# A change to a kernel

A Trainium2 kernel in Tile. Each change is traced through the code before it is run; then its result is given, and at the end why.

## The inputs

From the reference program:

~~~python
D_MODEL = 2048
BATCH = 1
SEQ = 256
DEPTH = 1
N_META = 16
EPS = 1e-6
HEAD_DIM = 64
N_Q_HEADS = 16
N_KV_HEADS = 2
GROUP = N_Q_HEADS // N_KV_HEADS
WINDOW = 128
BLOCK = 128
Q_DIM = N_Q_HEADS * HEAD_DIM
KV_DIM = N_KV_HEADS * HEAD_DIM
LRU_WIDTH = 1024
LRU_BLOCKS = 16
LRU_BW = LRU_WIDTH // LRU_BLOCKS
CONV_W = 4
LRU_C = 8.0
IN_DIM = Q_DIM + 2 * KV_DIM + 2 * LRU_WIDTH
MIX_DIM = Q_DIM + LRU_WIDTH
PEER_HEADS = 8
N_KEYS = 128
N_EXPERTS = N_KEYS * N_KEYS
PEER_TOPK = 16
PEER_DK = 256
PEER_DK_HALF = PEER_DK // 2
PEER_CHUNK = 128
kernel_name = "hymba_swa_rglru_peer_block"
_drawn_inputs = setup_inputs
def setup_inputs(seed: int = 0) -> dict:
    key = jax.random.key(seed)
    ks = jax.random.split(key, 24)
    f32 = jnp.float32
    def nrm(k, shape, scale):
        return jax.random.normal(k, shape, f32) * scale
    def gain(k, shape):
        return 1.0 + 0.02 * jax.random.normal(k, shape, f32)
    u_a = jax.random.uniform(ks[10], (DEPTH, LRU_WIDTH), f32, 0.9, 0.999)
    sig_l = u_a ** (1.0 / LRU_C)
    lru_lambda = jnp.log(sig_l) - jnp.log1p(-sig_l)
    return {
        "x": jax.random.normal(ks[0], (BATCH, SEQ, D_MODEL), f32),
        "meta_tokens": nrm(ks[1], (N_META, D_MODEL), 1.0),
        "norm_mix_g": gain(ks[2], (DEPTH, D_MODEL)),
        "w_in": nrm(ks[3], (DEPTH, D_MODEL, IN_DIM), D_MODEL ** -0.5),
        "b_in": nrm(ks[4], (DEPTH, IN_DIM), 0.02),
        "sinks": nrm(ks[5], (DEPTH, N_Q_HEADS), 0.5),
        "conv_w": nrm(ks[6], (DEPTH, CONV_W, LRU_WIDTH), CONV_W ** -0.5),
        "conv_b": nrm(ks[7], (DEPTH, LRU_WIDTH), 0.02),
        "w_r": nrm(ks[8], (DEPTH, LRU_BLOCKS, LRU_BW, LRU_BW), LRU_BW ** -0.5),
        "b_r": nrm(ks[9], (DEPTH, LRU_BLOCKS, LRU_BW), 0.02),
        "w_i": nrm(ks[11], (DEPTH, LRU_BLOCKS, LRU_BW, LRU_BW), LRU_BW ** -0.5),
        "b_i": nrm(ks[12], (DEPTH, LRU_BLOCKS, LRU_BW), 0.02),
        "lru_lambda": lru_lambda,
        "gn_attn_g": gain(ks[13], (DEPTH, Q_DIM)),
        "gn_lru_g": gain(ks[14], (DEPTH, LRU_WIDTH)),
        "w_out": nrm(ks[15], (DEPTH, MIX_DIM, D_MODEL), MIX_DIM ** -0.5),
        "norm_ffn_g": gain(ks[16], (DEPTH, D_MODEL)),
        "peer_wq": nrm(ks[17], (DEPTH, D_MODEL, PEER_HEADS * PEER_DK), D_MODEL ** -0.5),
        "peer_sub_keys": nrm(ks[18], (DEPTH, PEER_HEADS, 2, N_KEYS, PEER_DK_HALF), PEER_DK_HALF ** -0.5),
        "peer_u": nrm(ks[19], (DEPTH, N_EXPERTS, D_MODEL), D_MODEL ** -0.5),
        "peer_v": nrm(ks[20], (DEPTH, N_EXPERTS, D_MODEL), 0.5),
        "final_norm_g": gain(ks[21], (D_MODEL,)),
    }
def setup_inputs(seed=0):
    import zlib
    import numpy as np
    out = dict(_drawn_inputs(seed))
    spreads = {}
    factors = {'sinks': 7.096, 'b_r': 5.897, 'b_i': 4.55, 'final_norm_g': 2.764}
    for name, (base, spread) in spreads.items():
        noise = np.random.default_rng([zlib.crc32(name.encode()), seed]).standard_normal(out[name].shape)
        drawn = base * np.exp(spread * noise) if base else spread * noise
        out[name] = __import__('jax').numpy.asarray(drawn.astype(out[name].dtype))
    for name, factor in factors.items():
        out[name] = (out[name] * factor).astype(out[name].dtype)
    return out
~~~

## The kernel

This version passes the check below. Parts that the changes do not touch are left out, as marked.

~~~python
from contextlib import ExitStack
import concourse.bass as bass
import concourse.tile as tile
# ... lines 4 to 11 stand in the diff
ALU = mybir.AluOpType
AX = mybir.AxisListType
PSUM = bass.MemoryType.PSUM
DRAM = bass.MemoryType.DRAM
D = 2048
KD = 16
NM = 16
S = 256
T = NM + S
EPS = 1e-6
NEG = -1e30
LOW = -3.0e38
# ... lines 24 to 37 stand in the diff
GM = 41
RB = 3
PUMP = 1200.0
@with_exitstack
def trunk_kernel(ctx, tc, hT_d, par_d, sink_d, fg_d, win_d, wr_d, wi_d, wout_d, wq_d, sk_d, u_d, v_d, out_d):
    nc = tc.nc
    V, SC, PE, GP = nc.vector, nc.scalar, nc.tensor, nc.gpsimd
    cst = ctx.enter_context(tc.tile_pool(name="cst", bufs=1))
# ... lines 46 to 52 stand in the diff
    ident = cst.tile([128, 128], F32, name="ident")
    iota = cst.tile([128, 128], F32, name="iota")
    ones = cst.tile([128, 128], F32, name="ones")
    epsc = cst.tile([128, 1], F32, name="epsc")
    c8 = cst.tile([128, 8], F32, name="c8")
    rs2c = cst.tile([128, 2], F32, name="rs2c")
    sinks = cst.tile([128, 16], F32, name="sinks")
    prow = cst.tile([128, 1], F32, name="prow")
    def pcol(base, i):
        return par[:, base + i:base + i + 1]
    def bcast(ap, shape):
        return ap.to_broadcast(shape)
    items = []
    later = {}
    box = {}
    def add(src, fn):
        items.append((src, fn))
        return len(items) - 1
    def at(slot, fn):
        later.setdefault(slot, []).append(fn)
    def load(src):
        raw = st.tile([128, 1024], F32, tag="raw", name="raw", bufs=RB)
        nc.sync.dma_start(raw, src)
        return raw
    def split(raw):
        out = []
        for i in range(2):
            r = raw[:, 512 * i:512 * i + 512]
            hi = st.tile([128, 512], F32R, tag="hi", name="hi")
            box["hi"] = SC.activation(hi, r, AF.Copy)
            lo = st.tile([128, 512], F32R, tag="lo", name="lo")
            box["lo"] = V.tensor_tensor(lo, r, hi.bitcast(F32), ALU.subtract)
            out.append((hi, lo))
        return out
    def mm_half(acc, parts, xh, xl, k0, first, last):
        for k in range(8):
            hi, lo = parts[k // 4]
            c = slice(128 * (k % 4), 128 * (k % 4) + 128)
            PE.matmul(acc, hi[:, c], xh[:, k0 + k, :], start=first and k == 0, stop=False)
            PE.matmul(acc, hi[:, c], xl[:, k0 + k, :], start=False, stop=False)
            PE.matmul(acc, lo[:, c], xh[:, k0 + k, :], start=False, stop=last and k == 7)
    def mm_pair(acc, parts, x, k0, first, last):
        for k in range(8):
            hi, lo = parts[k // 4]
# ... lines 97 to 101 left out
    def aux_tile():
        return ps.tile([128, 512], F32, tag="aux", name="aux", bufs=4)
    def add_block(w_blk, xs, n, post):
        mine = {}
        def first(parts):
# ... lines 107 to 115 left out
    def add_pair(w_blk, x_of, post):
        mine = {}
        def first(parts):
# ... lines 119 to 133 left out
    f1 = f1x.enter_context(tc.tile_pool(name="f1", bufs=1))
# ... lines 135 to 148 left out
    zt = f1.tile([128, 128], F32, name="zt")
# ... lines 150 to 164 left out
    def start_up():
        GP.memset(epsc, EPS)
        warm = f1.tile([128, 1], F32, name="warm")
# ... lines 168 to 179 left out
    def consts():
        GP.memset(ones, 1.0)
        make_identity(nc, ident)
        GP.iota(iota, pattern=[[1, 128]], base=0, channel_multiplier=0, allow_small_or_imprecise_dtypes=True)
        GP.iota(prow, pattern=[[0, 1]], base=0, channel_multiplier=1, allow_small_or_imprecise_dtypes=True)
        GP.memset(zt, 0.0)
        GP.dma_start(sinks, bass.AP(tensor=sink_d.tensor, offset=sink_d.offset, ap=[[0, 128], [1, 16]]))
# ... lines 187 to 194 left out
        GP.affine_select(out=vmask[:, :64], in_=vmask[:, :64], pattern=[[0, 64]],
                         compare_op=ALU.is_ge, fill=0.0, base=NM - 1, channel_multiplier=-1)
        GP.affine_select(out=vmask[:, 64:], in_=vmask[:, 64:], pattern=[[0, 64]],
                         compare_op=ALU.is_ge, fill=0.0, base=-NM, channel_multiplier=1)
        GP.memset(masks, 0.0)
        GP.affine_select(out=masks[:, NM:NM + 128], in_=masks[:, NM:NM + 128], pattern=[[1, 128]],
                         compare_op=ALU.is_ge, fill=NEG, base=-1, channel_multiplier=-1)
        GP.affine_select(out=masks[:, NM + 128:], in_=masks[:, NM + 128:], pattern=[[-1, 128]],
                         compare_op=ALU.is_ge, fill=NEG, base=0, channel_multiplier=1)
# ... lines 204 to 220 left out
    def decay_():
# ... lines 222 to 225 left out
        SC.activation(sp[1], sp[1], AF.Exp, scale=-1.0)
# ... lines 227 to 231 left out
        for d in (13, 11, 9, 7, 5, 3, 1):
            V.tensor_tensor(sp[3], sp[3], sp[2], ALU.mult)
            V.tensor_scalar(sp[3], sp[3], 1.0 / d, None, ALU.add)
        V.tensor_tensor(sp[3], sp[3], sp[1], ALU.mult)
        V.scalar_tensor_tensor(sp[3], sp[3], 2.0, sp[0], ALU.mult, ALU.add)
        V.tensor_scalar(c8, sp[3], -8.0, None, ALU.mult)
    def evict(acc, b, lo_t, dst, func=AF.Identity):
        n = T - lo_t
        tm = f0.tile([128, T], F32, tag="evt", name="evt", bufs=2)
        V.tensor_tensor(tm[:, :n], acc, rstd1[:, lo_t:], ALU.mult)
        SC.activation(dst, tm[:, :n], func, bias=pcol(BIN, b))
    def xb_post(b):
        def post(acc):
            if b == 0:
                at(NS1 + 1, lambda: conv(acc, b))
# ... lines 247 to 249 left out
    def conv(acc, b):
# ... lines 251 to 253 left out
        V.tensor_scalar(c, x[:, 0:T], pcol(CW, b), pcol(CB, b), ALU.mult, ALU.add)
        for tap in range(1, 4):
            V.scalar_tensor_tensor(c, x[:, tap:tap + T], pcol(CW, tap * 8 + b), c, ALU.mult, ALU.add)
    def lru_gates(b):
        for i, (dst, bb) in enumerate(((tR, BR), (tI, BI))):
            p = aux_tile()
            PE.matmul(p[:, :T], bd[:, i, b, :], tC[:, b, :], start=True, stop=True)
            box["sig"] = SC.activation(dst[:, b, :], p[:, :T], AF.Sigmoid, bias=pcol(bb, b))
        V.tensor_tensor(tC[:, b, :], tI[:, b, :], tC[:, b, :], ALU.mult)
    def lru_decay(b):
        with tc.issue_after(box["sig"].ins):
            SC.activation(tA[:, b, :], tR[:, b, :], AF.Exp, scale=c8[:, b:b + 1])
            box["tanh"] = SC.activation(tR[:, b, :], tR[:, b, :], AF.Tanh, scale=c8[:, b:b + 1])
        SC.activation(tI[:, b, :], tA[:, b, :], AF.Square)
        V.scalar_tensor_tensor(tR[:, b, :], tI[:, b, :], 1.0, tR[:, b, :], ALU.add, ALU.mult)
    def lru_mult(b):
        with tc.issue_after(box.get("exp", box["tanh"]).ins):
            box["sqrt"] = SC.activation(tR[:, b:b + 2, :], tR[:, b:b + 2, :], AF.Sqrt, scale=-1.0)
    def lru_scan(b):
# ... lines 273 to 280 stand in the diff
        v2 = f1.tile([128, 2, NM], F32, name="v2")
        V.tensor_copy(v2, bcast(vT[:, None, 0:NM], [128, 2, NM]))
        PE.transpose(p[:2 * NM, :128], v2.rearrange("p e k -> p (e k)"), ident)
        V.tensor_tensor(vm, p[:2 * NM, :128], vmask, ALU.mult)
        for c in range(2):
            o, n = CH[c + 1]
            p = aux_tile()
            PE.transpose(p[:n, :128], vT[:, o:o + n], ident)
            for e in range(2):
                V.tensor_copy(vz[:n, c, e, 64 * e:64 * e + 64], p[:n, 64 * e:64 * e + 64])
    qTs = {}
# ... lines 292 to 294 left out
    def q_post(j):
        def post(acc):
            qTs[j] = f1.tile([128, S], F32, tag="q", name="q", bufs=3)
            evict(acc, QB + j, NM, qTs[j])
        return post
    def scores(j, tb):
# ... lines 301 to 303 left out
        s = f1.tile([128, 2, T + 1], F32, tag="s", name="s", bufs=3)
        nm = f1.tile([128, 4], F32, tag="nm", name="nm", bufs=3)
        for e in range(2):
            p = aux_tile()
            PE.matmul(p[:, :nk], q[64 * e:64 * e + 64, tb * 128:tb * 128 + 128],
                      kT[64 * e:64 * e + 64, :nk], start=True, stop=True)
            V.scalar_tensor_tensor(s[:, e, :nk], p[:, :nk], 0.125, mk[:, :nk], ALU.mult, ALU.add)
        GP.tensor_copy(s[:, :, nk:nk + 1], sinks[:, 2 * j:2 * j + 2].rearrange("p (e o) -> p e o", o=1))
        V.tensor_reduce(out=nm[:, 0:2], in_=s[:, :, :nk + 1], axis=AX.X, op=ALU.max, negate=True)
        with tc.issue_after(box.get("sqrt", box["sig"]).ins):
            for e in range(2):
                box["exp"] = SC.activation(s[:, e, :nk + 1], s[:, e, :nk + 1], AF.Exp, bias=nm[:, e:e + 1], accum_out=nm[:, 2 + e:3 + e])
        V.reciprocal(nm[:, 2:4], nm[:, 2:4])
        for e in range(2):
            V.tensor_scalar(s[:, e, :nk], s[:, e, :nk], nm[:, 2 + e:3 + e], None, ALU.mult)
# ... lines 319 to 347 left out
        if id(ss) not in seen:
# ... lines 349 to 392 left out
        at(SQ, lambda b=b: lru_mult(b))
    for j in range(8):
        s_ = add_block(win_d[QB + j], xt_src, S, q_post(j))
        for tb in range(2):
# ... lines 397 to 405 left out
    def out_first(n):
        def fn(parts):
            if n == 0:
                f0x.close()
                box["f3x"] = ExitStack()
                box["f3"] = box["f3x"].enter_context(tc.tile_pool(name="f3", bufs=2))
                box["xr"] = [f2.tile([128, KD, S], F32R, tag=t, name=f"xr{t}") for t in ("t1", "t2")]
                box["h2T"] = hT[:, :, NM:]
            accs[n] = acc_tile()[:, :S]
            mm_half(accs[n], parts, box["mAh"], mAl, 0, True, True)
            h = box["h2T"][:, n, :]
            V.tensor_tensor(h, accs.pop(n), h, ALU.add)
        return fn
    def out_second(n):
        def fn(parts):
            acc = acc_tile()[:, :S]
            xrh, xrl = box["xr"]
            h2T = box["h2T"]
            mm_half(acc, parts, mLh, mLl, 0, True, True)
            hl = box["f3"].tile([128, S], F32, tag="hl", name="hl")
            V.tensor_tensor(hl, acc, rsL, ALU.mult)
            V.tensor_tensor(h2T[:, n, :], h2T[:, n, :], hl, ALU.add)
            SC.activation(xrh[:, n, :], h2T[:, n, :], AF.Copy, scale=pcol(G2, n))
            V.scalar_tensor_tensor(xrl[:, n, :], h2T[:, n, :], pcol(G2, n), xrh[:, n, :].bitcast(F32), ALU.mult, ALU.subtract)
            if n == 0:
                SC.activation(ss2, h2T[:, n, :], AF.Square)
            else:
                sq = box["f3"].tile([128, S], F32, tag="sq2", name="sq2")
                SC.activation(sq, h2T[:, n, :], AF.Square)
                V.tensor_tensor(ss2, ss2, sq, ALU.add)
            if n % 4 == 3:
                GP.dma_start(h2_d[:, n - 3:n + 1, :], h2T[:, n - 3:n + 1, :])
        return fn
    at(s_ + 2, lambda: rstd_row(ssL, S, 1024, rsL, f1))
    for n in range(NLEAD):
        add(wout_d[n, 1], out_first(n))
    for n in range(NLEAD):
        add(wout_d[n, 0], out_second(n))
    for n in range(NLEAD, KD):
        add(wout_d[n, 1], out_first(n))
        add(wout_d[n, 0], out_second(n))
    def open_wq():
        box["f3x"].close()
        f1x.close()
        xx = box["xx"] = ExitStack()
        xpool = box["xpool"] = xx.enter_context(tc.tile_pool(name="xpool", bufs=1, side="right"))
        box["x"] = xpool.tile([128, KD, 2, S], F32R, tag="xc", name="xc")
# ... lines 453 to 458 stand in the diff
        box["top"] = rp.tile([128, 2, 16, 16], F32, name="top")
        box["tix"] = rp.tile([128, 2, 16, 16], U32, name="tix")
        box["f4x"] = ExitStack()
        f4 = box["f4"] = box["f4x"].enter_context(tc.tile_pool(name="f4", bufs=2))
        box["sk"] = f4.tile([128, 16, NKEY], F32, name="skT", bufs=1)
        GP.dma_start(box["sk"], sk_d)
    def norm2():
        rstd_row(ss2, S, D, rstd2, box["f4"])
        p = aux_tile()
        for tb in range(2):
            PE.matmul(p[:, tb:tb + 1], ss2[:, tb * 128:tb * 128 + 128], ones[:, 0:1], start=True, stop=True)
        SC.activation(rs2c, p[:, 0:2], AF.Sqrt, bias=epsc, scale=1.0 / D)
        V.reciprocal(rs2c, rs2c)
    def xnorm(k):
        tm = box["f4"].tile([128, S], F32, tag="xn", name="xn")
        xh, xl = box["x"][:, :, 0, :], box["x"][:, :, 1, :]
        with tc.issue_after(box["lo"].ins):
            V.scalar_tensor_tensor(tm, box["h2T"][:, k, :], pcol(G2, k), rstd2, ALU.mult, ALU.mult)
        SC.activation(xh[:, k, :], tm, AF.Copy)
        V.tensor_tensor(xl[:, k, :], tm, xh[:, k, :].bitcast(F32), ALU.subtract)
    def top_scores(tb, hp):
        s = box["s"][:, tb, hp, :]
        for r in range(2):
            m = box["top"][:, tb, hp, 8 * r:8 * r + 8]
            V.max(out=m, in_=s)
            V.max_index(out=box["tix"][:, tb, hp, 8 * r:8 * r + 8], in_max=m, in_values=s)
            if r == 0:
                V.match_replace(out=s, in_to_replace=m, in_values=s, imm_value=LOW)
    def key_scores(hp):
        q = box.pop(("q", hp))
        p = aux_tile()
        for tb in range(2):
            PE.matmul(p[:, tb * 128:tb * 128 + 128], q[:, tb * 128:tb * 128 + 128], box["sk"][:, hp, :], start=True, stop=True)
        SC.activation(box["s"][:, :, hp, :], p[:, :256].rearrange("p (b k) -> p b k", k=128), AF.Copy)
        for tb in range(2):
            box["tops"].append((tb, hp))
    def wq_post(hp):
        def post(acc):
            q = box["f4"].tile([128, S], F32, tag="q", name="q")
            SC.activation(q, acc, AF.Copy)
            box["q", hp] = q
        return post
    box["tops"] = []
    def do_top():
        if box["tops"]:
            with tc.issue_after(box["lo"].ins):
                top_scores(*box["tops"].pop(0))
    xr_src = lambda: box["xr"]
    wq0 = len(items)
    at(wq0 - 1, open_wq)
    at(wq0, norm2)
    for hp in range(16):
        s_ = add_block(wq_d[hp], xr_src, S, wq_post(hp))
# ... lines 512 to 523 stand in the diff
        best = rp.tile([128, NH, 16], F32, name="best")
# ... lines 525 to 533 stand in the diff
            yield 400
            for src, dst in ((top[:, tb], cand), (ixf, ecan)):
                sv = src.rearrange("p (h q) k -> p h q k", q=2)
                a_, b_ = sv[:, :, 0, :], sv[:, :, 1, :]
                for a in range(8):
                    nb = NBS[a]
                    V.tensor_tensor(dst[:, :, OFFS[a]:OFFS[a] + nb], b_[:, :, 0:nb],
                                    bcast(a_[:, :, a:a + 1], [128, NH, nb]), ALU.add)
                V.tensor_tensor(dst[:, :, 42:50], a_[:, :, 8:16], bcast(b_[:, :, 0:1], [128, NH, 8]), ALU.add)
                yield 1000
            for h in range(NH):
# ... lines 545 to 550 left out
                        V.match_replace(out=c, in_to_replace=m, in_values=c, imm_value=LOW)
                yield 600
            V.tensor_copy(posf, pos)
            for h in range(NH):
                V.tensor_tensor(eq, bcast(iota[:, None, 0:NCAND], [128, 16, NCAND]),
                                bcast(posf[:, h, :, None], [128, 16, NCAND]), ALU.is_equal)
                yield 900
                V.tensor_tensor(eq, eq, bcast(ecan[:, h, None, :], [128, 16, NCAND]), ALU.mult)
                yield 900
                V.tensor_reduce(out=es[:, h, :], in_=eq, axis=AX.X, op=ALU.add)
                yield 900
# ... lines 562 to 614 stand in the diff
    at(a0, open_a)
    for c in range(NKEY):
        s_ = add_pair(u_d[c], x_src, a_post(c))
        at(s_ - 1, lambda: pump(PUMP))
        at(s_, lambda: pump(PUMP))
    def close_a():
# ... lines 621 to 708 stand in the diff
        SC.activation(zz[:, 5:6], zz[:, 4:5], AF.Sqrt, bias=epsc, scale=1.0 / D)
        V.reciprocal(zz[:, 6:7], zz[:, 5:6])
    def output(tb, q, pool=False, queue=None):
        r = box["zz", tb][:, 6:7]
        ot = slot_out(tb, q)
        g = box["fin"][:, q, :]
        if pool:
            SC.activation(ot, box["o"][tb][q], AF.Copy, scale=r)
            GP.tensor_tensor(ot, ot, g, ALU.mult)
        else:
# ... lines 719 to 738 stand in the diff
    nxt = split(raw0[0])
    for k in range(2, 8):
        xg(k)
    consts()
    for i, (src, fn) in enumerate(items):
        box["i"] = i
        cur = nxt
        if i == 0:
            for k in range(8, KD):
                xg(k)
            nxt = split(raw0[1])
        elif i + 1 < len(items):
            nxt = split(load(items[i + 1][0]))
# ... lines 752 to 760 stand in the diff
            peer_u, peer_v, final_norm_g):
    import numpy as np
    c = np.ascontiguousarray
    h = np.concatenate([meta_tokens, x[0]], axis=0)
    hT = c(h.T.reshape(KD, 128, T).transpose(1, 0, 2))
    order = [hh for j in range(8) for hh in (j, j + 8)]
    q0, k0, v0, x0, g0 = 0, 1024, 1152, 1280, 2304
    cols = np.concatenate([np.arange(x0, x0 + 1024), np.arange(k0, k0 + 128), np.arange(v0, v0 + 128)]
                          + [np.arange(64 * hh, 64 * hh + 64) for hh in order]
                          + [np.arange(g0, g0 + 1024)])
    qperm = np.concatenate([np.arange(64 * hh, 64 * hh + 64) for hh in order])
    def blocks(w):
        n = w.shape[1] // 128
        return c(w.reshape(2, 8, 128, n, 128).transpose(3, 0, 2, 1, 4)).reshape(n, 2, 128, 1024)
    def colsT(a):
        return a.reshape(-1, 128).T
    par = c(np.concatenate([
        colsT(norm_mix_g[0]), colsT(norm_ffn_g[0]), colsT(conv_w[0].reshape(-1)), colsT(conv_b[0]),
        colsT(b_r[0].reshape(-1)), colsT(b_i[0].reshape(-1)), colsT(lru_lambda[0]),
        colsT(gn_lru_g[0]), colsT(gn_attn_g[0][qperm]), colsT(b_in[0][cols])], axis=1))
    win = blocks(w_in[0][:, cols])
    rows = np.concatenate([1024 + np.arange(1024), qperm])
    wout = blocks(w_out[0][rows])
# ... lines 784 to 790 stand in the diff
        "wout": wout, "wq": wq, "sk": sk, "u": u, "v": v,
    }
def kernel(**inputs):
    import numpy as np
    import concourse.bacc as bacc
    from concourse.bass_utils import run_bass_kernel_spmd
    arrays = _layout(**{k: np.asarray(v) for k, v in inputs.items()})
    nc = bacc.Bacc("TRN2", target_bir_lowering=False, num_devices=1)
    aps = [nc.dram_tensor(k, a.shape, mybir.dt.from_np(a.dtype), kind="ExternalInput").ap() for k, a in arrays.items()]
    out = nc.dram_tensor("out", (S, D), F32, kind="ExternalOutput").ap()
    with tile.TileContext(nc) as tc:
        trunk_kernel(tc, *aps, out)
    r = run_bass_kernel_spmd(nc, [arrays], core_ids=[0])
    return r.results[0]["out"].reshape(1, S, D)
~~~

## The check

Each version is built for the chip and then run in the instruction-level simulator with its race detector on. The run must end, and the outputs must be finite and agree with the reference within bounds. A version can fail by a data race, a semaphore race, a deadlock, NaN or inf, wrong values, a read of memory that it has not written, or a refusal by the build. The simulator fills memory that was never written with NaN and refuses most reads of bytes that still belong to an earlier tile. Tile gives a tile its slot at its first write; tiles of one tag take their slots in the order in which the code first writes them, while other ready work may be reordered; a deadlock over slots is found when the kernel is built.

## Change 1, to the kernel above

~~~diff
--- before.py
+++ after.py
@@ -4,8 +4,10 @@
 from concourse import mybir
 from concourse.masks import make_identity
 from concourse._compat import with_exitstack
+from concourse.ap import dram_disjoint_views
 F32 = mybir.dt.float32
 F32R = mybir.dt.float32r
+BF16 = mybir.dt.bfloat16
 I32 = mybir.dt.int32
 U32 = mybir.dt.uint32
 AF = mybir.ActivationFunctionType
@@ -24,14 +26,19 @@
 NKEY = 128
 NH = 8
 TOPK = 16
+DATA = mybir.DependencyInfo(mybir.DependencyClass.Sync, mybir.DependencyReason.DATA)
 G1, G2, CW, CB, BR, BI, LAM, GNR, GNA, BIN = 0, 16, 32, 64, 72, 80, 88, 96, 104, 112
 NPAR = 138
 XB, KB_, VB, QB, GB = 0, 8, 9, 10, 18
 NBS = [16, 8, 5, 4, 3, 2, 2, 2]
 OFFS = [0, 16, 24, 29, 33, 36, 38, 40]
 NCAND = 50
-C_A = 88
-C_B = NKEY - C_A
+NEXP = NKEY * NKEY
+ROW = 4 * 128
+CAPS = (30, 48, 30)
+BASES = (0, 30, 78)
+NT = 108
+AHEAD = 3
 NLEAD = 3
 NS1 = 1
 SQ = 28
@@ -46,7 +53,8 @@
     st = ctx.enter_context(tc.tile_pool(name="st", bufs=5))
     dr = ctx.enter_context(tc.tile_pool(name="dr", bufs=1, space=DRAM))
     h2_d = dr.tile([128, KD, S], F32, name="h2_d")
-    g_d = [dr.tile([NKEY * 128 * 128, 1], F32, name=f"g_d{tb}") for tb in range(2)]
+    wg_d = nc.dram_tensor("wg_d", (NEXP + 1, ROW), F32, kind="Internal").ap()
+    act_v, *gate_v = dram_disjoint_views(wg_d, 3)
     ps_x = ExitStack()
     ps = ps_x.enter_context(tc.tile_pool(name="ps", bufs=4, space=PSUM))
     par = cst.tile([128, NPAR], F32, name="par")
@@ -273,8 +281,11 @@
         V.tensor_tensor(tC[:, b, :], tC[:, b, :], tR[:, b, :], ALU.mult)
         V.tensor_tensor_scan(tR[:, b, :], tA[:, b, :], tC[:, b, :], 0.0, ALU.mult, ALU.add)
     def zero_gates(i):
-        rows = g_d[i // 16].rearrange("(p r n) o -> p r (n o)", p=128, n=128)
-        nc.sync.dma_start(rows[:, 8 * (i % 16):8 * (i % 16) + 8, :], bcast(zt[:, None, :], [128, 8, 128]))
+        if i == 0:
+            nc.sync.dma_start(wg_d[0:1, :].rearrange("o (p n) -> (o p) n", n=128), zt[0:4, :])
+        rows = wg_d[1 + 512 * i:513 + 512 * i, 128:384].rearrange("(p r) (a n) -> p r a n", p=128, a=2)
+        for r in range(4):
+            nc.sync.dma_start(rows[:, r], bcast(zt[:, None, :], [128, 2, 128]))
     CH = [(0, NM), (NM, 128), (NM + 128, 128)]
     def v_rows():
         p = aux_tile()
@@ -453,6 +464,11 @@
         idp = xx.enter_context(tc.tile_pool(name="idp", bufs=1, side="right"))
         box["ix"] = idp.tile([128, 2, 128], I32, name="gix")
         box["gw"] = idp.tile([128, 2, 128], F32, name="gw")
+        box["id"] = idp.tile([128, 2, S], BF16, name="idT")
+        box["iw"] = idp.tile([128, NT], I32, name="iw")
+        box["iv"] = idp.tile([128, NT], I32, name="iv")
+        box["ovf"] = idp.tile([128, NKEY], F32, name="ovf")
+        box["nov"] = idp.tile([128, 1], I32, name="nov")
         rx = box["rx"] = ExitStack()
         rp = box["rp"] = rx.enter_context(tc.tile_pool(name="rp", bufs=1, side="right"))
         box["s"] = rp.tile([128, 2, 16, NKEY], F32, name="s_sb")
@@ -512,12 +528,9 @@
         at(s_ + 1, lambda hp=hp: key_scores(hp))
         at(s_ - 1, lambda hp=hp: xnorm(hp))
         at(s_, do_top)
-    state = {"budget": 0.0, "gates": False}
+    state = {"budget": 0.0}
     def routing():
-        rp, top, tix = box["rp"], box["top"], box["tix"]
-        while box["tops"]:
-            top_scores(*box["tops"].pop(0))
-            yield 1010
+        rp, top, tix, idT = box["rp"], box["top"], box["tix"], box["id"]
         ixf = rp.tile([128, 16, 16], F32, name="ixf")
         cand = rp.tile([128, NH, NCAND], F32, name="cand")
         ecan = rp.tile([128, NH, NCAND], F32, name="ecan")
@@ -525,9 +538,15 @@
         pos = rp.tile([128, NH, 16], U32, name="pos")
         posf = rp.tile([128, NH, 16], F32, name="posf")
         es = rp.tile([128, NH, 16], F32, name="es")
+        ei = rp.tile([128, NH, 16], I32, name="ei")
+        e1 = rp.tile([128, NH, 16], I32, name="e1")
         zs = rp.tile([128, NH], F32, name="zs")
         eq = rp.tile([128, 16, NCAND], F32, name="eq")
+        box["tops"].sort(key=lambda t: t[0])
         for tb in range(2):
+            while box["tops"] and box["tops"][0][0] == tb:
+                top_scores(*box["tops"].pop(0))
+                yield 1010
             V.tensor_copy(ixf, tix[:, tb])
             xv = ixf.rearrange("p (h q) k -> p h q k", q=2)[:, :, 0, :]
             V.tensor_scalar(xv, xv, 128.0, None, ALU.mult)
@@ -562,53 +581,150 @@
             V.tensor_copy(zs, best[:, :, 0])
             V.tensor_tensor(best, best, bcast(zs[:, :, None], [128, NH, 16]), ALU.subtract)
             SC.activation(best, best, AF.Exp, scale=rs2c[:, tb:tb + 1])
-            V.tensor_scalar(box["ix"][:, tb], es.rearrange("p h k -> p (h k)"), 128.0, prow, ALU.mult, ALU.add)
-            yield 300
+            V.tensor_scalar(posf, es, 1.0, float(ROW), ALU.add, ALU.mult)
+            V.tensor_scalar(box["ix"][:, tb], posf.rearrange("p h k -> p (h k)"), prow, float(128 * (tb + 1)), ALU.add, ALU.add)
+            yield 500
             V.tensor_reduce(out=zs, in_=best, axis=AX.X, op=ALU.add)
             V.reciprocal(zs, zs)
             V.tensor_tensor(box["gw"][:, tb].rearrange("p (h k) -> p h k", k=16), best, bcast(zs[:, :, None], [128, NH, 16]), ALU.mult)
+            scatter(tb)
             yield 600
-        for j in range(128):
-            for tb in range(2):
-                GP.indirect_dma_start(out=g_d[tb], out_offset=bass.IndirectOffsetOnAxis(ap=box["ix"][:, tb, j:j + 1], axis=0),
-                                      in_=box["gw"][:, tb, j:j + 1], in_offset=None, compute_op=ALU.add)
-    def to_gates():
-        box["rx"].close()
-        box["wbx"] = ExitStack()
-        wpb = box["wbx"].enter_context(tc.tile_pool(name="wpb", bufs=1, side="right"))
-        box["wB"] = wpb.tile([128, C_B, S], F32, name="wB")
-        state["gates"] = True
+            V.tensor_copy(ei, es)
+            V.tensor_scalar(e1, ei, 7, None, ALU.arith_shift_right)
+            V.tensor_scalar(ei, ei, 127, None, ALU.bitwise_and)
+            V.tensor_copy(es, e1)
+            V.tensor_copy(posf, ei)
+            p = aux_tile()
+            for i, src in enumerate((es, posf)):
+                PE.transpose(p[:, i * 128:i * 128 + 128], src.rearrange("p h k -> p (h k)"), ident)
+            V.tensor_copy(idT[:, :, tb * 128:tb * 128 + 128], p[:, 0:256].rearrange("p (i t) -> p i t", t=128))
+            yield 1300
+        yield from lists()
+    def scatter(tb):
+        flat = gate_v[tb].rearrange("e c -> (e c)").rearrange("(n o) -> n o", o=1)
+        before = []
+        for h in range(NH):
+            mine = []
+            for k in range(16):
+                j = 16 * h + k
+                d = GP.indirect_dma_start(out=flat, out_offset=bass.IndirectOffsetOnAxis(ap=box["ix"][:, tb, j:j + 1], axis=0),
+                                          in_=box["gw"][:, tb, j:j + 1], in_offset=None, compute_op=ALU.add).ins
+                tc.add_to_no_dep_group(f"g{tb}{h}", d)
+                if k:
+                    tc.declare_no_dep(d, group=f"g{tb}{h}", reason="the experts of one head of a token differ")
+                else:
+                    for b in before:
+                        tc.add_manual_dep(d, b.name, DATA, reason="adds of another head may meet")
+                mine.append(d)
+            before = mine
+    def lists():
+        lp, idT = box["lp"], box["id"]
+        iob, tri, onb = box["iob"], box["tri"], box["onb"]
+        cnt = aux_tile()[:, :256].rearrange("p (b c) -> p b c", c=128)
+        for t in range(0, S, 4):
+            oh = lp.tile([128, 4, 2, 128], BF16, tag="oh", name="oh", bufs=2)
+            V.tensor_tensor(oh, bcast(iob[:, None, None, :], [128, 4, 2, 128]),
+                            bcast(idT[:, :, t:t + 4].rearrange("p i t -> p t i")[:, :, :, None], [128, 4, 2, 128]), ALU.is_equal)
+            for j in range(4):
+                PE.matmul(cnt[:, t // 128, :], oh[:, j, 1, :], oh[:, j, 0, :], start=(t + j) % 128 == 0, stop=(t + j) % 128 == 127)
+            yield 1300
+        F = lp.tile([128, 2, 128], F32, name="F", bufs=1)
+        V.tensor_scalar(F, cnt, 0.5, None, ALU.is_gt)
+        cl = lp.tile([128, 3, 128], F32, name="cl", bufs=1)
+        V.tensor_tensor(cl[:, 1], F[:, 0], F[:, 1], ALU.mult)
+        V.tensor_tensor(cl[:, 0], F[:, 0], cl[:, 1], ALU.subtract)
+        V.tensor_tensor(cl[:, 2], F[:, 1], cl[:, 1], ALU.subtract)
+        cb = lp.tile([128, 3, 128], BF16, name="cb", bufs=1)
+        V.tensor_copy(cb, cl)
+        yield 1800
+        pp, pt = aux_tile(), aux_tile()
+        flat = cb.rearrange("p k c -> p (k c)")
+        PE.matmul(pp[:, :384], tri, flat, start=True, stop=True)
+        PE.matmul(pt[:, :384], onb, flat, start=True, stop=True)
+        tot = lp.tile([128, 3, 128], F32, name="tot", bufs=1)
+        cum = lp.tile([128, 3, 128], F32, name="cum", bufs=1)
+        V.tensor_copy(tot, pt[:, :384].rearrange("p (k c) -> p k c", c=128))
+        for k in range(3):
+            V.tensor_tensor_scan(cum[:, k, :], ones, tot[:, k, :], 0.0, ALU.mult, ALU.add)
+        yield 1500
+        over = lp.tile([128, 3], F32, name="over", bufs=1)
+        for k in range(3):
+            V.tensor_scalar(over[:, k:k + 1], cum[:, k, 127:128], -128.0 * CAPS[k], 0.0, ALU.add, ALU.max)
+        V.tensor_reduce(out=over[:, 0:1], in_=over, axis=AX.X, op=ALU.add)
+        V.tensor_copy(box["nov"], over[:, 0:1])
+        V.tensor_tensor(cum, cum, tot, ALU.subtract)
+        V.tensor_tensor(cum, cum, pp[:, :384].rearrange("p (k c) -> p k c", c=128), ALU.add)
+        yield 1900
+        fits = tot
+        for k in range(3):
+            V.scalar_tensor_tensor(fits[:, k, :], cum[:, k, :], 128.0 * CAPS[k], cl[:, k, :], ALU.is_lt, ALU.mult)
+            V.tensor_scalar(cum[:, k, :], cum[:, k, :], 128.0 * BASES[k] + 1.0, None, ALU.add)
+        V.tensor_tensor(cl, cl, fits, ALU.subtract)
+        V.tensor_tensor(box["ovf"], cl[:, 0], cl[:, 1], ALU.add)
+        V.tensor_tensor(box["ovf"], box["ovf"], cl[:, 2], ALU.add)
+        yield 2800
+        V.tensor_tensor(cum, cum, fits, ALU.mult)
+        V.tensor_tensor(F[:, 0], cum[:, 0], cum[:, 1], ALU.add)
+        V.scalar_tensor_tensor(F[:, 0], F[:, 0], -1.0, cum[:, 2], ALU.add, ALU.add)
+        si = lp.tile([128, 2, 128], I32, name="si", bufs=1)
+        sb = lp.tile([128, 2, 128], BF16, name="sb", bufs=1)
+        V.tensor_copy(si[:, 0], F[:, 0])
+        V.tensor_scalar(si[:, 1], si[:, 0], 7, None, ALU.arith_shift_right)
+        V.tensor_scalar(si[:, 0], si[:, 0], 127, None, ALU.bitwise_and)
+        V.tensor_copy(sb, si)
+        yield 2200
+        pl = aux_tile()[:, :2 * NT].rearrange("p (w t) -> p w t", t=NT)
+        for g in range(0, NKEY, 4):
+            ea = lp.tile([128, 4, 128], BF16, tag="ea", name="ea", bufs=2)
+            eb = lp.tile([128, 4, NT], BF16, tag="eb", name="eb", bufs=2)
+            ew = lp.tile([128, 4, 2, NT], BF16, tag="ew", name="ew", bufs=2)
+            V.tensor_tensor(ea, bcast(iob[:, None, :], [128, 4, 128]), bcast(sb[:, 0, g:g + 4, None], [128, 4, 128]), ALU.is_equal)
+            V.tensor_tensor(eb, bcast(iob[:, None, 0:NT], [128, 4, NT]), bcast(sb[:, 1, g:g + 4, None], [128, 4, NT]), ALU.is_equal)
+            for j in range(4):
+                SC.activation(ew[:, j, 0, :], eb[:, j, :], AF.Copy, scale=float(g + j))
+            SC.activation(ew[:, :, 1, :], eb, AF.Copy, scale=box["row1"])
+            for j in range(4):
+                PE.matmul(pl, ea[:, j], ew[:, j], start=g + j == 0, stop=g + j == NKEY - 1)
+            yield 1300
+        lf = lp.tile([128, 2, NT], F32, name="lf", bufs=1)
+        V.tensor_copy(lf, pl)
+        V.scalar_tensor_tensor(lf[:, 0], lf[:, 0], 128.0, lf[:, 1], ALU.mult, ALU.add)
+        V.tensor_copy(box["iw"], lf[:, 0])
+        V.tensor_scalar(lf[:, 1], lf[:, 0], -1.0, 0.0, ALU.add, ALU.max)
+        V.tensor_copy(box["iv"], lf[:, 1])
+        yield 1200
     def pump(ns):
         with tc.issue_after(box["lo"].ins):
-            pump_(ns)
-    def pump_(ns):
-        state["budget"] = min(state["budget"] + ns, 1500.0)
-        while state["budget"] > 0 and not state["gates"]:
-            try:
-                state["budget"] -= next(box["r"])
-            except StopIteration:
-                to_gates()
-    def wslot(c):
-        return box["wA"][:, c, :] if c < C_A else box["wB"][:, c - C_A, :]
+            state["budget"] = min(state["budget"] + ns, 1500.0)
+            while state["budget"] > 0:
+                try:
+                    state["budget"] -= next(box["r"])
+                except StopIteration:
+                    break
     def open_a():
         box["f4x"].close()
         f2x.close()
         box["wax"] = ExitStack()
-        wpa = box["wax"].enter_context(tc.tile_pool(name="wpa", bufs=1))
-        box["wA"] = wpa.tile([128, C_A, S], F32, name="wA")
-        box["hp"] = box["wax"].enter_context(tc.tile_pool(name="hp", bufs=2))
-        box["ws"] = box["wax"].enter_context(tc.tile_pool(name="ws", bufs=2))
+        box["hp"] = box["wax"].enter_context(tc.tile_pool(name="hp", bufs=3))
+        box["pb"] = box["wax"].enter_context(tc.tile_pool(name="pb", bufs=3))
+        lp = box["lp"] = box["wax"].enter_context(tc.tile_pool(name="lp", bufs=2))
+        iob = box["iob"] = lp.tile([128, 128], BF16, name="iob", bufs=1)
+        tri = box["tri"] = lp.tile([128, 128], BF16, name="tri", bufs=1)
+        onb = box["onb"] = lp.tile([128, 128], BF16, name="onb", bufs=1)
+        row1 = box["row1"] = lp.tile([128, 1], F32, name="row1", bufs=1)
+        GP.tensor_copy(iob, iota)
+        GP.tensor_copy(onb, ones)
+        GP.affine_select(out=tri, in_=onb, pattern=[[1, 128]], compare_op=ALU.is_ge, fill=0.0, base=-1, channel_multiplier=-1)
+        GP.iota(row1, pattern=[[0, 1]], base=1, channel_multiplier=1, allow_small_or_imprecise_dtypes=True)
         box["r"] = routing()
     def a_post(c):
         def post(acc):
-            if c == C_A - 1 and not state["gates"]:
-                for _ in box["r"]:
-                    pass
-                to_gates()
             half = box["hp"].tile([128, S], F32, tag="hs", name="hs")
             SC.activation(half, acc[:, S:], AF.Copy)
             V.tensor_tensor(half, acc[:, :S], half, ALU.add)
-            SC.activation(wslot(c), half, AF.Gelu_apprx_tanh)
+            a = box["hp"].tile([128, 2, 128], F32, tag="at", name="at")
+            SC.activation(a.rearrange("p b t -> p (b t)"), half, AF.Gelu_apprx_tanh)
+            nc.scalar.dma_start(act_v[1 + 128 * c:129 + 128 * c, :].rearrange("p (a t) -> p a t", t=128)[:, 0::3, :], a)
         return post
     x_src = lambda: box["x"]
     a0 = len(items)
@@ -621,88 +737,91 @@
         ps_x.close()
         box["bx"] = ExitStack()
         pob = box["bx"].enter_context(tc.tile_pool(name="pob", bufs=1, space=PSUM, reuse_waits="tile"))
-        pb = box["pb"] = box["bx"].enter_context(tc.tile_pool(name="pb", bufs=2, reuse_waits="tile"))
         box["o"] = [[pob.tile([128, 512], F32, name=f"oacc{tb}_{q}") for q in range(4)] for tb in range(2)]
         fin = box["xpool"].tile([128, 12, 512], F32, tag="xc", name="fin")
         box["fin"], box["fin2"] = fin[:, 0:8, :], fin[:, 8:12, :]
+    spare = {k: list(range(BASES[k], BASES[k] + CAPS[k])) for k in range(3)}
+    order = []
+    singles = [(k, spare[k].pop(0)) for _ in range(CAPS[0]) for k in (0, 2)]
+    tail = [(2, T_) for k, T_ in singles if k == 2][-3:]
+    singles = [x for x in singles if x not in tail]
+    for i in range(CAPS[1]):
+        order.append((1, spare[1].pop(0)))
+        while singles and len(order) - i - 1 < (i + 1) * (2 * CAPS[0] - 3) // CAPS[1]:
+            order.append(singles.pop(0))
+    order += singles + tail
+    first_at, last_at = {}, {}
+    for i, (k, _) in enumerate(order):
+        for tb in ((0,), (0, 1), (1,))[k]:
+            first_at.setdefault(tb, i)
+            last_at[tb] = i
+    def gather(i):
+        k, T_ = order[i]
+        raw = box["pb"].tile([128, D], F32, tag="vr", name="vr", bufs=4)
+        wg = box["pb"].tile([128, ROW], F32, tag="wg", name="wg", bufs=4)
+        src = (wg[:, :256], wg[:, :], wg[:, :256])[k]
+        GP.indirect_dma_start(out=src, out_offset=None, in_=wg_d, in_offset=bass.IndirectOffsetOnAxis(ap=box["iw"][:, T_:T_ + 1], axis=0),
+                              element_offset=256 if k == 2 else 0)
+        GP.indirect_dma_start(out=raw, out_offset=None, in_=v_d, in_offset=bass.IndirectOffsetOnAxis(ap=box["iv"][:, T_:T_ + 1], axis=0))
+        box["got", i] = raw, wg
+    def prepare(raw, wg, k, scale=None):
+        pb = box["pb"]
+        w = pb.tile([128, 2, 128], F32, tag="w", name="w", bufs=2)
+        wh = pb.tile([128, 2, 128], F32R, tag="wh", name="wh")
+        wl = pb.tile([128, 2, 128], F32R, tag="wl", name="wl")
+        a4 = wg.rearrange("p (a t) -> p a t", t=128)
+        if k == 1:
+            V.tensor_tensor(w, a4[:, 0::3, :], a4[:, 1:3, :], ALU.mult)
+            t_ = slice(0, 2)
+        else:
+            t_ = slice(k // 2, k // 2 + 1)
+            V.tensor_tensor(w[:, k // 2, :], a4[:, 0, :], a4[:, 1, :], ALU.mult)
+        if scale is not None:
+            V.tensor_scalar(w, w, scale, None, ALU.mult)
+        SC.activation(wh[:, t_], w[:, t_], AF.Copy)
+        V.tensor_tensor(wl[:, t_], w[:, t_], wh[:, t_].bitcast(F32), ALU.subtract)
+        parts = []
+        for h in range(2):
+            r = raw[:, 1024 * h:1024 * h + 1024]
+            hi = pb.tile([128, 1024], F32R, tag="vh", name="vh", bufs=4)
+            lo = pb.tile([128, 1024], F32R, tag="vl", name="vl", bufs=4)
+            SC.activation(hi, r, AF.Copy)
+            V.tensor_tensor(lo, r, hi.bitcast(F32), ALU.subtract)
+            parts.append((hi, lo))
+        return wh, wl, parts
+    def multiply(ready, k, first=(), stop=()):
+        wh, wl, parts = ready
+        for tb in ((0,), (0, 1), (1,))[k]:
+            for h in range(2):
+                vh, vl = parts[h]
+                for n, (a, b) in enumerate(((wh, vh), (wh, vl), (wl, vh))):
+                    for q in range(2):
+                        PE.matmul(box["o"][tb][2 * h + q], a[:, tb, :], b[:, 512 * q:512 * q + 512],
+                                  start=tb in first and n == 0, stop=tb in stop and n == 2)
+    def leftovers():
+        n = nc.values_load(box["nov"][0:1, 0:1], min_val=0, max_val=NEXP)
+        with tc.If(n > 0):
+            with tc.For_i(0, NKEY, 1) as c:
+                pb = box["pb"]
+                raw = pb.tile([128, D], F32, tag="vr", name="vr", bufs=4)
+                wg = pb.tile([128, ROW], F32, tag="wg", name="wg", bufs=4)
+                nc.sync.dma_start(raw, v_d[bass.ds(c * 128, 128), :])
+                nc.sync.dma_start(wg, wg_d[bass.ds(c * 128 + 1, 128), :])
+                multiply(prepare(raw, wg, 1, box["ovf"][:, bass.ds(c, 1)]), 1)
     def load_fg():
-        with tc.issue_after(box["hrd"].ins):
-            GP.dma_start(box["fin"][:, 0:4, :], bass.AP(tensor=fg_d.tensor, offset=fg_d.offset, ap=[[0, 128], [512, 4], [1, 512]]))
-    def gate_load(c):
-        gt = box["gt", c] = box["ws"].tile([128, 2, 128], F32, tag="gt", name="gt", bufs=3)
+        nc.sync.dma_start(box["fin"][:, 0:4, :], bass.AP(tensor=fg_d.tensor, offset=fg_d.offset, ap=[[0, 128], [512, 4], [1, 512]]))
+    def residual(k):
+        hr = box["hr", k] = box["pb"].tile([128, S], F32, tag="hr", name="hr", bufs=2)
+        nc.sync.dma_start(hr, h2_d[:, k, :])
+    def add_residual(k):
+        hr = box["hr", k]
         for tb in range(2):
-            GP.dma_start(gt[:, tb, :], g_d[tb].rearrange("(c e t) o -> e c (t o)", c=NKEY, e=128)[:, c, :])
-    def gate_mul(c):
-        gt = box["gt", c]
-        w = wslot(c)
-        V.tensor_tensor(w, w, gt.rearrange("p b t -> p (b t)"), ALU.mult)
-    def w_split(c):
-        wh = box["ws"].tile([128, S], F32R, tag="wh", name="wh")
-        wl = box["ws"].tile([128, S], F32R, tag="wl", name="wl")
-        src = wslot(c)
-        SC.activation(wh, src, AF.Copy)
-        V.tensor_tensor(wl, src, wh.bitcast(F32), ALU.subtract)
-        box["w", c] = (wh, wl)
-    def b_mm(c, hf, tb, parts, q):
-        wh, wl = box["w", c]
-        ts_ = slice(tb * 128, tb * 128 + 128)
-        o = box["o"][tb][hf * 2 + q]
-        vh, vl = parts[q]
-        first, last = c == 0, c == NKEY - 1
-        return ((o, wh[:, ts_], vh, first, False), (o, wh[:, ts_], vl, False, False),
-                (o, wl[:, ts_], vh, False, last))
-    def emit(l):
-        for o, a, b, s0, s1 in l:
-            PE.matmul(o, a, b, start=s0, stop=s1)
-    def b_half(c, hf):
-        def fn(parts):
-            if c < NKEY - 1:
-                for tb in range(2):
-                    l = [b_mm(c, hf, tb, parts, q) for q in range(2)]
-                    for i in range(3):
-                        emit([l[q][i] for q in range(2)])
-            else:
-                if hf == 0:
-                    box["last"] = parts
-                    warm = box["pb"].tile([128, 1], F32, name="warm", bufs=1)
-                    SC.activation(warm, box["w", c][0][:, 0:1].bitcast(F32), AF.Sqrt, scale=0.0)
-                else:
-                    both = (box["last"], parts)
-                    for tb in range(2):
-                        for h in range(2):
-                            for q in range(2):
-                                emit(b_mm(c, h, tb, both[h], q))
-                        stats(tb)
-                        if tb == 0:
-                            output(0, 0)
-                            output(0, 1)
-                    output(1, 0)
-                    output(1, 1, False, nc.scalar)
-                    output(1, 2)
-                    output(1, 3, True, nc.scalar)
-                    output(0, 2)
-                    output(0, 3)
-            if hf == 0 and c > 0 and c + 1 < NKEY:
-                w_split(c + 1)
-                if c + 2 < NKEY:
-                    gate_mul(c + 2)
-                if c + 4 < NKEY:
-                    gate_load(c + 4)
-            if c % 8 == 4 and hf == 0:
-                residual(c // 8)
-        return fn
-    def residual(k):
-        hr = box["pb"].tile([128, S], F32, tag="hr", name="hr")
-        box["hrd"] = GP.dma_start(hr, h2_d[:, k, :])
-        def mm():
-            for tb in range(2):
-                PE.matmul(box["o"][tb][k // 4][:, (k % 4) * 128:(k % 4) * 128 + 128],
-                          hr[:, tb * 128:tb * 128 + 128], ident, start=False, stop=False)
-        at(box["i"] + 3, mm)
+            PE.matmul(box["o"][tb][k // 4][:, (k % 4) * 128:(k % 4) * 128 + 128],
+                      hr[:, tb * 128:tb * 128 + 128], ident, start=False, stop=False)
     def slot_out(tb, q):
         return box["fin2"][:, q, :] if tb else box["fin"][:, 4 + q, :]
     def stats(tb):
-        zz = box["zz", tb] = box["pb"].tile([128, 8], F32, tag="zz", name="zz")
+        zz = box["zz", tb] = box["pb"].tile([128, 8], F32, tag="zz", name="zz", bufs=2)
         for q in range(4):
             SC.activation(slot_out(tb, q), box["o"][tb][q], AF.Square, accum_out=zz[:, q:q + 1])
         V.tensor_reduce(out=zz[:, 4:5], in_=zz[:, 0:4], axis=AX.X, op=ALU.add)
@@ -719,20 +838,44 @@
             V.scalar_tensor_tensor(ot, box["o"][tb][q], r, g, ALU.mult, ALU.mult)
         (queue or nc.sync).dma_start(out_d[tb * 128:tb * 128 + 128, q * 512:q * 512 + 512], ot)
     b0 = len(items)
-    for c in range(3):
-        at(b0 - 6, lambda c=c: gate_load(c))
-    at(b0 - 4, lambda: gate_mul(0))
-    at(b0 - 4, lambda: gate_mul(1))
-    at(b0 - 3, lambda: w_split(0))
-    at(b0 - 3, lambda: w_split(1))
-    at(b0 - 3, lambda: gate_load(3))
-    at(b0 - 3, lambda: gate_load(4))
-    at(b0 - 2, lambda: gate_mul(2))
-    at(b0 - 1, close_a)
-    at(b0 + 200, load_fg)
-    for c in range(NKEY):
-        for hf in range(2):
-            add(v_d[c, hf], b_half(c, hf))
+    at(b0 - 12, lambda: [None for _ in box["r"]])
+    for i in range(AHEAD):
+        at(b0 - 10, lambda i=i: gather(i))
+    def first_ready():
+        raw, wg = box["got", 0]
+        box["ready", 0] = prepare(raw, wg, order[0][0])
+    at(b0 - 2, first_ready)
+    def b_stage():
+        close_a()
+        n = len(order)
+        for i, (k, _) in enumerate(order):
+            if i + AHEAD < n:
+                gather(i + AHEAD)
+            if i + 1 < n:
+                raw, wg = box.pop(("got", i + 1))
+                box["ready", i + 1] = prepare(raw, wg, order[i + 1][0])
+            multiply(box.pop(("ready", i)), k, [t for t in range(2) if first_at[t] == i], [t for t in range(2) if last_at[t] == i])
+            if i == 1:
+                leftovers()
+            if i >= 4 and i % 5 == 4 and i // 5 < 16:
+                residual(i // 5)
+            if i >= 7 and i % 5 == 2 and i // 5 - 1 < 16:
+                add_residual(i // 5 - 1)
+            if i == 80:
+                load_fg()
+            if i == last_at[0]:
+                warm = box["pb"].tile([128, 1], F32, name="warm", bufs=1)
+                SC.activation(warm, epsc, AF.Sqrt, scale=0.0)
+                stats(0)
+                output(0, 0)
+                output(0, 1)
+                output(0, 2)
+                output(0, 3)
+        stats(1)
+        output(1, 0)
+        output(1, 1, False, nc.scalar)
+        output(1, 2)
+        output(1, 3, True, nc.scalar)
     start_up()
     xg(0)
     xg(1)
@@ -752,9 +895,10 @@
         fn(cur)
         for f in later.pop(i, []):
             f()
+    b_stage()
     box["bx"].close()
     box["wax"].close()
-    box["wbx"].close()
+    box["rx"].close()
     box["xx"].close()
 def _layout(x, meta_tokens, norm_mix_g, w_in, b_in, sinks, conv_w, conv_b, w_r, b_r, w_i, b_i,
             lru_lambda, gn_attn_g, gn_lru_g, w_out, norm_ffn_g, peer_wq, peer_sub_keys,
@@ -784,7 +928,7 @@
     wq = blocks(peer_wq[0])
     sk = c(peer_sub_keys[0].reshape(16, 128, 128).transpose(2, 0, 1))
     u = c(peer_u[0].reshape(128, 128, 2, 8, 128).transpose(0, 2, 4, 3, 1)).reshape(128, 2, 128, 1024)
-    v = c(peer_v[0].reshape(128, 128, 2, 1024).transpose(0, 2, 1, 3))
+    v = c(peer_v[0])
     return {
         "hT": hT, "par": par, "sink": c(sinks[0][np.array(order)]), "fg": c(final_norm_g), "win": win,
         "wr": c(w_r[0].reshape(8, 2, 64, 64)), "wi": c(w_i[0].reshape(8, 2, 64, 64)),
~~~

### Trace

1. The diff, hunk by hunk.
 - Imports: `dram_disjoint_views`, `BF16`.
 - Constants: `ROW` = 512, `CAPS` (30, 48, 30), `NT` = 108, `AHEAD` = 3. `C_A` and `C_B` go.
 - DRAM: `wg_d` of 16385 rows of 512 with three views replaces `g_d`.
 - `zero_gates`: clears row 0 and columns 128:384 of the other rows.
 - `open_wq`: five more tiles in `idp` (right side).
 - `routing`: two more tiles in `rp`, new scatter indices, transposed ids, then `scatter` and `lists`.
 - `open_a`: `wA` and `ws` go. `hp` has 3 bufs, and `pb` and `lp` open here. `to_gates`, which closed `rx` and opened `wB`, goes.
 - `a_post`: activations go to DRAM through `act_v`.
 - Stage B: `gather`, `prepare`, `multiply`, `leftovers`, residuals, `b_stage`.
 - End: `rx` closes after `wax`.
 - Layout: `v = c(peer_v[0])`.

2. Coverage of `wg_d`. `zero_gates(i)` covers rows 1+512i to 512+512i, so i = 0 gives 1..512, i = 16 gives 8193..8704 and i = 31 gives 15873..16384. Row 0 gets four pieces of 128 from `zt[0:4, :]`. The activations write `[:, 0::3, :]` of four pieces, columns 0:128 and 384:512, for c = 0..127. Is any gathered column unwritten? Kind 0 reads 0:256, kind 1 reads 0:512, and kind 2 starts at 256 and reads 256. All are covered.

3. Scatter index. It is (e + 1)·512 + p + 128·(tb + 1). For e = 0, p = 0, tb = 0 it is 640, row 1 column 128. For e = 16383, p = 127, tb = 1 it is 8388608 + 127 + 256 = 8388991. Does fp32 lose it? The Trainium skill's page "VectorE: DVE Perf Modes" keeps integers exact below 2^24, so it does not.

4. Do accumulating DMAs meet? "DMA: Bandwidth & Descriptors" warns that an accumulate beside another access of the same bytes loses data. Within one head the 16 experts of a token differ, and each partition has its own column. Between heads every k > 0 gets `tc.add_manual_dep(d, b.name, DATA, ...)` on all 16 of the head before, while k = 0 keeps its ordinary tracking. For head 0, k = 0 keeps the dependency on the clearing DMAs. How the three views are tracked against `wg_d` is in an unprinted helper, so nothing is claimed on it.

5. PSUM groups in `lists`. `cnt` holds two groups in one bank: t 0..127 in columns 0:128, then t 128..255 in 128:256. The second `start` clears bits, not data, and the first group is finished by then. `pl` is one group of 128 matmuls, 216 columns. Each vector operation on these takes one PSUM input. Both close.

6. List values. A slot value of cum + 128·base + 1, less one, gives -1 for an expert not listed. The shift by 7 then gives -1, which matches none of 0..107 in `iob`. Empty slots yield `iw` = 0, the zero row, and `iv` = max(-1, 0) = 0. This closes.

7. Stage B order. The loop gives 48 double blocks, 57 singles and a tail of three of kind 2, or 108 in all. `order[0]` is (1, 0), so both token blocks start at i = 0 and all eight banks get one `start` each. `leftovers` at i = 1 adds without start. The last residual is loaded at i = 79 and added at i = 82, before either block's stop.

8. Ring depth. At i = 1 the gathers have reached 4, and blocks 3 and 4 remain unprepared. `vr` and `wg` have 4 slots, so a leftover pass can take a free one. `vh` needs two slots per block, and with one block ready ahead that is 4 of 4. No cycle is seen.

9. SBUF space. With `wA` gone, is there room for `pb`, which now lives beside `rp`? All tiles of `pb`, `lp`, `hp`, `rp`, `idp` and `xpool` belong to pools that are open together. `open_a` opens the first three in `wax`, and the end reads `box["wax"].close()` and then `box["rx"].close()`. The bytes per partition, padded to 32:
 - `cst`: 3·512 + 4·32 + 64 + 576 = 2304 (printed tiles only).
 - `st`: hi 10240, lo 10240, raw 12288 = 32768.
 - `hp`: hs 3072 + at 3072 = 6144.
 - `pb`: vr 32768, wg 8192, w 2048, wh 3072, wl 3072, vh 16384, vl 16384, hr 2048, zz 64, warm 32 = 84064.
 - `lp`: iob, tri, onb, row1 800; oh 4096; F 1024; cl 1536; cb 768; tot 1536; cum 1536; over 32; si 1024; sb 512; ea 2048; eb 1728; ew 3456; lf 864 = 20960.
 - `xpool`: 16·2·256·4 = 32768.
 - `idp`: ix, gw, id 3072; iw, iv 896; ovf 512; nov 32 = 4512.
 - `rp`: s 16384; top, tix 4096; ixf 1024; cand, ecan 3200; best, pos, posf, es, ei, e1 3072; zs 32; eq 3200 = 31008.

10. The running sum is 2304 + 32768 = 35072; + 6144 = 41216; + 84064 = 125280; + 20960 = 146240; + 32768 = 179008; + 4512 = 183520; + 31008 = 214528. The Trainium skill's page "SBUF — State Buffer" leaves 224 − 16 ≈ 208 KiB, or 212992 bytes. The sum is 1536 bytes over, before any unseen tile of `cst`.

11. Is the method sound on the passing kernel? In stage A it had 2304 + 32768 + 90112 + 2048 + 7168 + 32768 + 2048 + 29984 = 199200. After `rx` closed and `wB` (40960) opened it had 210176, and with its small `pb` (2144) 212320. Both fit under about 212,800, and the second by only about 500. That version made room by closing `rx` before `wB`. The new one has no such close, since `to_gates` is removed and `rx` lives to the end.

12. Could the sum be smaller? `f4x` and `f2x` are closed in `open_a` and are not counted. `fin` shares tag `xc` and is not counted twice. `w` with `bufs=2` and `hr` with `bufs=2` are counted as such. Slots given at first write do not shrink a pool's reservation when each tag owns its `bufs` slots. The excess stays, with the caveat that the limit is given as approximate.

13. Weighing. Indices, coverage, PSUM groups and ring depths close. The disjoint views and the runtime loop of `leftovers` rest on the builder and remain possible troubles. The space excess is met first, at the build, on every schedule. The forecast is a refusal for lack of SBUF space, held with moderate confidence because the margin is 1536 bytes.

Verdict before the run: the build refuses it (chance of passing: 38 in 100).

### Result

The version was refused by the build.

~~~text
ValueError: Not enough space for pool "lp" with 20.46875 kb per partition, max_allocated=0 in MemoryType.SB. There was 18.8125 kb per partition left
  Pool allocated at kernel.py:710
  line 946, in kernel: trunk_kernel(tc, *aps, out)
~~~

## Trying a fix

Steps 9 and 10 found this: the 20.46875 kb asked for `lp` are step 9's 20960 bytes, and 18.8125 kb are left, so the shortage is 1696 bytes against step 10's 1536. Halving `oh` returns 2048.

~~~diff
--- before.py
+++ after.py
@@ -623,5 +623,5 @@
         cnt = aux_tile()[:, :256].rearrange("p (b c) -> p b c", c=128)
         for t in range(0, S, 4):
-            oh = lp.tile([128, 4, 2, 128], BF16, tag="oh", name="oh", bufs=2)
+            oh = lp.tile([128, 4, 2, 128], BF16, tag="oh", name="oh", bufs=1)
             V.tensor_tensor(oh, bcast(iob[:, None, None, :], [128, 4, 2, 128]),
                             bcast(idT[:, :, t:t + 4].rearrange("p i t -> p t i")[:, :, :, None], [128, 4, 2, 128]), ALU.is_equal)
~~~

One `oh` slot takes `lp` to 18912 bytes, or 18.46875 kb, which leaves 352 bytes of the 18.8125 kb. Each new `oh` then waits for the four matmuls on the previous one. Those matmuls stand earlier in the code and need nothing later, so no slot cycle arises. No later SBUF pool is printed. The disjoint views, the manual dependencies and the runtime loop in `leftovers` were hidden by the refusal and are the main risk. Chance of passing: 60 in 100.

The patched version passed the check.

The pass bears out the shortage, since with one `oh` slot fewer the pool fits; the patched version was not run on a chip. The patch cures the fault and gives up the second `oh` slot, so a new one-hot tile cannot be written while the previous one is still being read. One slot for `ew` would return 1728 bytes, also enough by the printed sums, but that was not run. The views, the manual dependencies and `leftovers` now build and pass, though whether the loop body ran is not shown.

## Why change 1 failed

The rule, from the message, is that a pool must fit whole in what remains. Every tag owns its `bufs` slots, even where `oh` and `ew` are used one after the other. In the passing kernel `pb` opened only in `close_a`, after `to_gates` had closed `rx`, so the routing tiles never had to fit beside `pb` or `wB`.

On a chip. The build refuses this version, so no program exists and nothing reaches a chip.

The trace in hindsight. The real cause was reached, in steps 9 and 10. Their excess of 1536 bytes falls 160 bytes short of the message's shortage, a gap that printed tiles do not explain. Two steps misread the code, neither of which touches the cause. Step 4 swaps the branches of `scatter`: `tc.declare_no_dep` is called for k > 0, and only k = 0 gets `tc.add_manual_dep` on the 16 adds of the head before. Step 7 gives `order[0]` as (1, 0), but `BASES[1]` is 30, so it is (1, 30); its kind is still 1 and both token blocks do start at i = 0.

Step 2 tested columns but not time. `gather(i)` at `b0 - 10` reads `wg_d` before the last `a_post` calls write their activations. Slots fill by rising `c`, so the early blocks likely hold written rows. The patched version keeps these reads and passed.

Step 13's doubts about the views and `leftovers` rested on unprinted builder behaviour. The build of the failing version stopped at the pool and could not settle them. The patched version leaves those lines alone and passed, so the builder accepts them; it does not show that `n > 0` was ever met.

To carry over. When a change opens a pool earlier, closes one later or makes one larger, sum every pool that is then open together, `bufs` times padded size per tag. Where code order puts a gather before the last writes of its DRAM source, ask which rows it can name.
